# A change to a kernel

A Trainium2 kernel in raw Bass. Each change is traced through the code before it is run; then its result is given, and at the end why.

## The inputs

From the reference program:

~~~python
D_MODEL = 1024
BATCH = 1
SEQ = 256
DEPTH = 1
CHUNK = 64
Q_BLOCK = 128
EPS = 1e-6
FOX_HEADS = 4
FOX_DIM = 128
GDN_HEADS = 4
GDN_DK = 128
GDN_DV = 128
GDN_CONV = 4
SB_HEADS = 4
SB_DIM = 128
MEM_TOKENS = 256
MEM_HEADS = 4
MEM_DIM = 128
D_FF = 2816
FFN_CONV = 3
N_BRANCH = 3
FOX_W = FOX_HEADS * FOX_DIM
GDN_KW = GDN_HEADS * GDN_DK
GDN_VW = GDN_HEADS * GDN_DV
SB_W = SB_HEADS * SB_DIM
MEM_W = MEM_HEADS * MEM_DIM
IN_SPLITS = (
    FOX_W, FOX_W, FOX_W, FOX_HEADS,
    GDN_KW, GDN_KW, GDN_VW, GDN_HEADS, GDN_HEADS, GDN_VW,
    SB_W, SB_W, SB_W,
    N_BRANCH * D_MODEL,
)
N_IN = sum(IN_SPLITS)
RET_WIDTH = D_MODEL // 2
RET_HEADS = 4
RET_HEAD_DIM = RET_WIDTH // RET_HEADS
CONV_WIDTH = D_MODEL - RET_WIDTH
CONV_GROUPS = 8
CONV_K = 3
MIX_WIDTH = RET_WIDTH + CONV_WIDTH
IN_COLS = 4 * RET_WIDTH + 3 * CONV_WIDTH
CHUNK_2 = 128
ROPE_BASE = 10000.0
N_GROUPS = 8
EXPERTS_PER_GROUP = 8
N_EXPERTS = N_GROUPS * EXPERTS_PER_GROUP
TOP_K = 2
MOE_BLOCK = 128
def setup_inputs(seed=0):
    out = dict(first_inputs(seed))
    for name, value in second_inputs(seed + 1).items():
        if name != "x":
            out[name + "_2"] = value
    return out
def setup_inputs(seed=0):
    import zlib
    import numpy as np
    out = dict(_drawn_inputs(seed))
    spreads = {}
    factors = {'fox_qnorm': 5.192,
     'fox_knorm': 7.632,
     'gdn_onorm': 3.56,
     'gate_bias': 8.0,
     'norm_xq': 8.0,
     'norm_mem': 8.0,
     'mq_norm': 8.0,
     'mk_norm': 8.0,
     'ffn_conv_b': 4.565,
     'ret_gn_w_2': 5.577,
     'norm2_w_2': 3.207,
     'router_g_b_2': 8.0,
     'router_e_b_2': 8.0,
     'final_norm_w_2': 2.845}
    for name, (base, spread) in spreads.items():
        noise = np.random.default_rng([zlib.crc32(name.encode()), seed]).standard_normal(out[name].shape)
        drawn = base * np.exp(spread * noise) if base else spread * noise
        out[name] = __import__('jax').numpy.asarray(drawn.astype(out[name].dtype))
    for name, factor in factors.items():
        out[name] = (out[name] * factor).astype(out[name].dtype)
    return out
~~~

## The kernel

This version passes the check below. Parts that the changes do not touch are left out, as marked.

~~~python
from contextlib import ExitStack
import numpy as np
import concourse.bass as bass
from concourse import mybir
ALU = mybir.AluOpType
ACT = mybir.ActivationFunctionType
F32 = mybir.dt.float32
I32 = mybir.dt.int32
BF16 = mybir.dt.bfloat16
F32R = mybir.dt.float32r
AX = mybir.AxisListType.X
P = 128
T = 256
TT = T // P
D = 1024
DC = D // P
# ... lines 17 to 22 left out
GROUP = 4
NG = E // GROUP
MAXPASS = T // CAP
# ... lines 26 to 33 left out
def columns(*parts):
    at, n = {}, 0
    for name, width in parts:
        at[name] = slice(n, n + width)
        n += width
    return at, n
C1, NC1 = columns(("ident", P), ("ones", 256), ("inv1024", P), ("eps", 1), ("before", P), ("slots", CAP),
# ... lines 41 to 45 left out
SM, NSM = columns(("norm_mix", DC), ("norm_xq", DC), ("norm_mem", DC), ("norm_ffn", DC), ("norm1", DC),
                  ("norm2", DC), ("final", DC), ("fox_q", 1), ("fox_k", 1), ("gdn_o", 1), ("mq", 1), ("mk", 1),
                  ("ret_gn", H), ("gate_b", 3 * DC), ("gdn_conv", 48), ("ffn_conv", 6 * FC), ("ffn_b", 2 * FC),
                  ("conv2", 12), ("rows", 3))
UNITS = [f"{_w}{_u}" for _w in ("gq", "gk", "gv", "gz", "fq", "fk", "fv", "sq", "sk", "sv") for _u in range(2)]
for _b in "acb":
    UNITS += [f"g{_b}00", f"g{_b}01", f"o{_b}_0", f"g{_b}10", f"g{_b}11", f"o{_b}_1"]
UNITS += [f"{_w}{_u}" for _w in ("out0", "out1", "mk", "mq", "mv", "mo_") for _u in range(2)]
UNITS += ["U0", "U1"]
for _j in range(FC // 2):
# ... lines 56 to 62 stand in the diff
            if name not in sems:
                sems[name] = ctx.enter_context(nc.semaphore(name))
            return sems[name]
        WORDS = 57000
        arena_at = -(-nc.sbuf_base // 32) * 32
        arena = ctx.enter_context(nc.sbuf_tensor("arena", [P, WORDS], F32))
        psum = ctx.enter_context(nc.psum_tensor("psum", [P, 8, 512], F32))
        warm_out = ctx.enter_context(nc.sbuf_tensor("warm_out", [P, 16], F32))
        n_iter_i = ctx.enter_context(nc.sbuf_tensor("n_iter_i", [P, 1], I32))
        def half(v, w=T):
            return v.rearrange("p (a b) -> p a b", b=w)
        def placed(name, at, shape, dtype=F32):
            assert at + int(np.prod(shape)) <= WORDS, (name, at, shape)
            t = nc.alloc_sbuf_tensor_at(name, [P, *shape], dtype, offset=arena_at + 4 * at)
            return t[(slice(None),) * (1 + len(shape))]
        def rounded(name, at, *shape):
            return placed(name, at, shape, F32R)
        def carve(stage, at, *parts):
            tensors = {}
            for name, *shape in parts:
                tensors[name] = placed(f"{stage}_{name}", at, shape)
                at += int(np.prod(shape))
            return tensors, at
        A, FREE = carve("a", 0, ("gdn_qk", H, 2, T), ("gdn_v", H, T), ("kd", 2 * H, 2, P), ("k_in", 2 * H, P),
                        ("k_tail", 2 * H, P), ("eg", H, T))
        RING = FREE
        raw = carve("w", RING, ("raw", RAW, UNIT))[0]["raw"]
# ... lines 90 to 93 left out
        B, LATE = carve("all", RINGS_END, ("c1", NC1), ("sm", NSM), ("rb", 72), ("x", DC, T), ("h", DC, T), ("h_lo", DC, T),
                        ("sq", DC, T))
        c1, sm, rb, x, h, sq = (B[k] for k in ("c1", "sm", "rb", "x", "h", "sq"))
        H_AT = LATE - 3 * DC * T
        h_high, h_low = rounded("h_high", H_AT, DC, T), rounded("h_low", H_AT + DC * T, DC, T)
        AB, _ = carve("a", LATE, ("t", 2 * H, P), ("u", 2 * H, P), ("fox_q", H, T), ("fox_k", H, T), ("fox_v", TT, 512),
# ... lines 100 to 102 left out
        A["tmp"] = carve("a", _ - DC * ROWS_W, ("tmp", 512))[0]["tmp"]
        A["h"] = carve("a", LATE, ("h", DC, T))[0]["h"]
        A["lm"], A["xx"] = (half(sq[:, 4 * i:4 * i + 4, :].rearrange("p a b -> p (a b)"), P) for i in range(2))
        A["gsb"] = half(sq[:, 4:8, :].rearrange("p a b -> p (a b)"), 512)
        A["tmp2"] = carve("a", LATE, ("tmp2", 4, 512))[0]["tmp2"]
# ... lines 108 to 110 left out
        yb = rounded("yb_high", LATE + 9 * W4, H, T), rounded("yb_low", LATE + 8 * W4, H, T)
        A["mixed"] = carve("a", 0, ("mixed", DC, T))[0]["mixed"]
        mixed = rounded("mixed_high", 3 * W4, DC, T), rounded("mixed_low", 5 * W4, DC, T)
        M, _ = carve("m", LATE, ("mem", DC, T), ("hm_hi", DC, T), ("hm_lo", DC, T), ("q", H, T), ("k", H, T), ("v", TT, 512),
# ... lines 115 to 117 left out
        F, _ = carve("f", LATE + DC * T, ("y", 3, 2, T), ("sa", 3, T), ("act", 2, T), ("act_hi", 4, T), ("act_lo", 4, T),
# ... lines 119 to 122 left out
        R, _ = carve("r", LATE, ("cat", DC, T), ("q", H, T), ("k", H, T), ("kraw", H, T), ("v", TT, 512), ("qraw", H, T),
                     ("g", H, T), ("gb", H, T), ("gc", H, T), ("pt", 2, 384))
        R["c2"] = carve("r", 0, ("c2", NC2))[0]["c2"]
        cat = rounded("cat_high", LATE + 2 * W4, DC, T), rounded("cat_low", LATE + 4 * W4, DC, T)
        R_G = LATE + DC * T + 6 * W4
        R_END = -(-_ // 8) * 8
        r_gained = rounded("r_gained_high", R_G, DC, T), rounded("r_gained_low", R_END, DC, T)
        X, X_END = carve("x", LATE, ("lg", TT, 72), ("one_g", TT, 8), ("el", TT, E), ("r", TT, 64),
                     ("gate", TT, E), ("member", TT, E), ("rank", TT, E), ("htok", TT, D), ("s", TT, GROUP * CAP),
                     ("sg", TT, GROUP * P), ("xt", DC, P), ("sil", P), ("act", P), ("actT", P), ("yb", T),
                     ("scat", T), ("count", 80))
# ... lines 134 to 139 stand in the diff
            return c1[base:base + rows, s.start + lo:s.start + lo + n]
        def S_(name, i=0, base=0, rows=P):
            c = SM[name].start + i
            return sm[base:base + rows, c:c + 1]
        ident = C("ident")
        class Banks:
            def __init__(self, name, banks):
                self.banks, self.name, self.units = banks, name, {}
            def fill(self, pe, unit):
# ... lines 149 to 153 left out
                return psum[:, self.banks[b], :]
# ... lines 155 to 159 left out
            def wait(self, eng, unit):
                n = self.units[unit]
                eng.wait_ge(*self.full(unit))
                return psum[:, self.banks[n % len(self.banks)], :]
# ... lines 164 to 170 left out
        E_W, E_END = carve("e", 0, *((f"{nm}{b}", *shape) for b in range(2)
                                 for nm, shape in (("gu", (DC, 2, 512)), ("dn", (4, D)))))
        assert E_END == RINGS_END
        E_W["gu2"] = carve("e", X_END, ("gu2", DC, 2, 512))[0]["gu2"]
        E_W["dn2"] = carve("e", H_AT + DC * T, ("dn2", 4, D))[0]["dn2"]
        E_W["gu3_lo"] = carve("e", RINGS_END + C1_EARLY, ("gu3_lo", DC // 2, 2, 512))[0]["gu3_lo"]
        E_W["gu3_hi"] = carve("e", H_AT - DC * T, ("gu3_hi", DC // 2, 2, 512))[0]["gu3_hi"]
        E_W["dn3"] = carve("e", X_END + 2 * SLOT, ("dn3", 4, D))[0]["dn3"]
        expert_dn = [E_W[f"dn{j}"] for j in range(GROUP)]
# ... lines 180 to 196 left out
        NORMS = ("mix", "mem", "xq", "ffn", "n1", "n2", "final")
        def quarter(name, q):
            return 4 * NORMS.index(name) + q + 1
# ... lines 200 to 209 left out
        def _(pe):
# ... lines 211 to 218 left out
            def chunk_of(pair, *at):
                return [v[(slice(None), *at)] for v in pair]
            HI = (h_high, h_low)
            def split_input(name):
                return "input_low", lambda k: quarter(name, k // 2)
# ... lines 224 to 260 left out
            def mean_square(name, first=0, last=DC):
                ps = aux.fill(pe, f"ms_{name}") if first == 0 else psum[:, 4 + aux.units[f"ms_{name}"] % 4, :]
                for k in range(first, last):
                    pe.wait_ge(sem("squares"), quarter(name, k // 2))
# ... lines 265 to 343 left out
            def pv(name, hd, ready, pt, v):
                ps = aux.fill(pe, f"{name}{hd}")
                pe.wait_ge(sem(ready), hd + 1)
                mm(ps[:, 0:T], v[:, 0, hd * P:(hd + 1) * P], pt[:, hd % 2, 0:T], start=True, stop=False,
                   skip_group_check=True)
                aux.filled(mm(ps[:, P:T], v[:, 1, hd * P:(hd + 1) * P], pt[:, hd % 2, T:384], start=False, stop=True,
                              skip_group_check=True), f"{name}{hd}")
# ... lines 351 to 360 left out
            def sb_sums(hd):
# ... lines 362 to 367 left out
                mm(ps[:, T:384], C("tri"), lk[:, T:384], start=False, stop=True,
                   skip_group_check=True).then_inc(sem("sb_sum"), 1)
# ... lines 370 to 530 left out
            def up(c):
# ... lines 532 to 535 left out
                for g in range(2):
                    for k in range(DC):
                        chunk_ready(ready, k, seen)
                        last = product(ps[:, g, :], chunk_of(w, k, slice(g * P, (g + 1) * P)),
                                       chunk_of(f_gained if c < 2 else HI, k, slice(None)), k == 0, k == DC - 1)
# ... lines 541 to 547 left out
            def down(j):
                w = parts(f"D{j}", 2)
                ends = j == FC // 2 - 1
                steps = [(c, n) for c in range(2) for n in range(DC)]
                for c, n in sorted(steps, key=lambda step: step[1] // 2) if ends else steps:
                    if n == 0:
                        pe.wait_ge(sem("ffn_act"), 2 * j + c + 1)
                    last = product(down_ps[n // 2][:, n % 2, :], chunk_of(w, c, slice(n * P, (n + 1) * P)),
                                   chunk_of((act_high, act_low), (2 * j + c) % 4, slice(None)),
                                   j == 0 and c == 0 and n % 2 == 0, ends and c == 1, skip_group_check=True)
# ... lines 558 to 561 left out
                done[f"D{j}"] = aux.full("down3") if ends else (sem("ffn_act_used"), 2 * j + 2)
# ... lines 563 to 580 left out
            pe.wait_ge(sem("input_low"), quarter("n1", 3))
# ... lines 582 to 615 left out
            for t in range(TT):
                aux.filled(mm(router_ps[t], C("ones", 1, 0, P), rb[0:1, :], start=False, stop=True), f"router{t}")
            for t in range(TT):
                for hf in range(2):
                    ps = proj.fill(pe, f"htok{t}{hf}")
                    for i in range(4):
                        last = nc.tensor.transpose(ps[:, i * P:(i + 1) * P], h[:, 4 * hf + i, t * P:(t + 1) * P], ident)
# ... lines 623 to 630 stand in the diff
            ps = aux.fill(pe, "rank")
            mm(ps[:, 0:E], C("before"), X["member"][:, 0, :], start=True, stop=True)
            mm(ps[:, E:2 * E], C("ones", n=P), X["member"][:, 0, :], start=True, stop=False)
            mm(ps[:, E:2 * E], C("before"), X["member"][:, 1, :], start=False, stop=True)
            mm(ps[:, 2 * E:3 * E], C("ones", n=P), X["member"][:, 0, :], start=True, stop=False)
            aux.filled(mm(ps[:, 2 * E:3 * E], C("ones", n=P), X["member"][:, 1, :], start=False, stop=True), "rank")
            keep_x(2, 3)
            pe.wait_ge(sem("zeroed"), 1)
            pe.wait_ge(sem("ranked"), 1)
            pe.wait_ge(sem("n_iter"), 1)
            n_iter = pe.value_load(n_iter_i[0:1, 0:1], min_val=NG, max_val=NG * MAXPASS)
            def gate_up(i, j):
                pe.wait_ge(sem(f"gu_loaded{j}"), gu_landed(j, i))
                for k in range(DC):
                    for s in range(4):
                        last = mm(half(psum[32 * s:32 * s + 32, GU_BANK[j % 2], 0:256], P),
                                  X["xt"][:, k, CAP * j:CAP * (j + 1)],
                                  expert_gu(j, k)[:, :, s * P:(s + 1) * P], start=(k == 0), stop=(k == DC - 1))
                last.then_inc(sem("gate_up"), 1)
            with pe.Fori(0, n_iter) as i:
                pe.wait_ge(sem("placed"), i + 1)
                for c in range(DC):
                    for t in range(TT):
                        last = mm(psum[:, 4 + c // 4, (c % 4) * P:(c % 4 + 1) * P], X["htok"][:, t, c * P:(c + 1) * P],
# ... lines 655 to 660 left out
                gate_up(i, 0)
                gate_up(i, 1)
                for j in range(GROUP):
                    q = i * GROUP + (j + 1)
                    if j >= 2:
                        gate_up(i, j)
                    if j == 0:
                        pe.wait_ge(sem("places"), i + 1)
                    for t in range(TT):
                        last = nc.tensor.transpose(psum[:, 7, 256 + t * P:256 + (t + 1) * P],
                                                   X["sg"][:, t, j * P:(j + 1) * P], ident)
                    last.then_inc(sem("scatter"), 1)
                    pe.wait_ge(sem("e_act"), q)
                    nc.tensor.transpose(psum[:, GU_BANK[j % 2], 256:384], X["act"], ident).then_inc(sem("e_turned"), 1)
                    pe.wait_ge(sem("e_actT"), q)
                    pe.wait_ge(sem("scatter_kept"), q)
                    pe.wait_ge(sem(f"dn_loaded{j}"), (i + 1) * 16)
                    for c in range(4):
                        for s in range(4):
                            last = mm(psum[32 * s:32 * s + 32, 7, 0:256], X["actT"][:, CAP * c:CAP * (c + 1)],
# ... lines 681 to 699 stand in the diff
            ac = nc.scalar.activation
            def link(ins):
                chain[0] += 1
                ins.then_inc(sem("act_chain"), 1)
                act.wait_ge(sem("act_chain"), chain[0])
            warmed = [0]
            def warm(function):
                n = warmed[0]
                ac(warm_out[0:1, n:n + 1], c1[0:1, C1["eps"]], function)
                warmed[0] += 1
            def root(unit, out, n=T):
                ps = aux.wait(act, unit)[:, 0:n]
                ps = ps if n == T else half(ps)
                link(ac(out, ps, ACT.Sqrt, bias=C("eps")))
                aux.release(act, unit)
                act.sem_inc(sem("root_ready"), 1)
            def squares(name, src, ready):
                for q in range(DC // 2):
                    act.wait_ge(*ready(q))
                    ac(sq[:, 2 * q:2 * q + 2, :], src[:, 2 * q:2 * q + 2, :], ACT.Square).then_inc(sem("squares"), 1)
# ... lines 720 to 723 left out
            def gained_high(name, src, ready, gain, dst):
                for k in range(DC):
                    if k % 2 == 0:
                        act.wait_ge(*ready(k // 2))
                    ac(dst[:, k, :], src[:, k, :], ACT.Copy, scale=S_(gain, k)).then_inc(sem("gained_high"), 1)
# ... lines 729 to 738 left out
            squares("mix", x, lambda q: (sem("x_loaded"), 16))
            ahead(UNITS[0], 0)
            warm(ACT.Sqrt)
# ... lines 742 to 745 left out
            cv = lambda ch, tap: S_("gdn_conv", 4 * ch + tap)
            def conv_dst(ch):
                return A["gdn_qk"][:, ch % H, ch // H, :] if ch < 2 * H else A["gdn_v"][:, ch % H, :]
            for nm, first in (("gq", 0), ("gk", H), ("gv", 2 * H)):
                for u in range(2):
                    ps = half(proj.wait(act, f"{nm}{u}"))
                    for i in range(2):
                        ch = first + 2 * u + i
                        last = ac(conv_dst(ch), ps[:, i, :], ACT.Copy, scale=cv(ch, 3))
# ... lines 755 to 758 left out
            ac(rw[0:H, 4, :], ps[0:H, 0:T], ACT.Abs, bias=S_("rows", 0, 0, H))
            ac(rw[64:64 + H, 4, :], ps[64:64 + H, 0:T], ACT.Abs, bias=S_("rows", 2, 64, H))
            link(ac(rw[32:32 + H, 2, :], ps[32:32 + H, 0:T], ACT.Sigmoid))
            ac(rw[0:H, 4, :], rw[0:H, 4, :], ACT.Exp, scale=-1.0)
            ac(A["st"][64:64 + H, 30:31], S_("rows", 1, 64, H), ACT.Exp)
            link(ac(rw[64:64 + H, 4, :], rw[64:64 + H, 4, :], ACT.Exp, scale=-1.0))
            ac(rw[0:H, 5, :], rw[0:H, 4, :], ACT.Ln, bias=1.0)
            ac(rw[64:64 + H, 5, :], rw[64:64 + H, 4, :], ACT.Ln, bias=1.0).then_inc(sem("rows_ln"), 1)
# ... lines 767 to 772 left out
            for hd in range(H):
# ... lines 774 to 776 left out
                ac(sq[:, 2 * hd:2 * hd + 2, :], A["gdn_qk"][:, hd, :, :], ACT.Square).then_inc(sem("gdn_sq"), 1)
# ... lines 778 to 807 left out
            for hd in range(H):
                ac(sq[:, hd, :], A["fox_q"][:, hd, :], ACT.Square).then_inc(sem("fox_sq_q"), 1)
            for hd in range(H):
                ac(sq[:, H + hd, :], A["fox_k"][:, hd, :], ACT.Square).then_inc(sem("fox_sq_k"), 1)
# ... lines 812 to 832 left out
            for t in range(TT):
                ps = aux.wait(act, f"turn_k{t}")
                for hd in range(H):
                    un = t * H + hd
                    ac(A["k_in"][:, un, :], ps[:, hd * P:(hd + 1) * P], ACT.Copy, scale=A["tok"][:, t, 16 + hd:17 + hd])
                    last = ac(A["k_tail"][:, un, :], ps[:, hd * P:(hd + 1) * P], ACT.Copy,
                              scale=A["tok"][:, t, 4 + hd:5 + hd])
                aux.emptied(last, f"turn_k{t}")
                ps = aux.wait(act, f"turn_v{t}")
                for hd in range(H):
                    un = t * H + hd
                    last = ac(A["v_in"][:, un, :], ps[:, hd * P:(hd + 1) * P], ACT.Copy,
                              scale=A["tok"][:, t, 8 + hd:9 + hd])
# ... lines 846 to 848 left out
            def solve_evac(lv, t):
                ps = aux.wait(act, f"x{lv}{t}")
                for hd in range(H):
                    un = t * H + hd
                    last = ac(A["xx"][:, un, :], ps[:, hd * P:(hd + 1) * P], ACT.Copy,
                              scale=A["tok"][:, t, 8 + hd:9 + hd])
# ... lines 855 to 857 left out
            def softmax_exp(buf, st, pre, hd, spans):
                act.wait_ge(sem(f"{pre}_max"), hd + 1)
                for t, (lo, n) in enumerate(spans):
                    last = ac(buf[:, hd % 2, lo:lo + n], buf[:, hd % 2, lo:lo + n], ACT.Exp,
                              bias=st[:, 8 * (hd % 2) + 2 + t:8 * (hd % 2) + 3 + t],
                              accum_out=st[:, 8 * (hd % 2) + 4 + t:8 * (hd % 2) + 5 + t])
# ... lines 864 to 895 left out
            def sb_log(hd):
# ... lines 897 to 904 left out
                ac(w, w, ACT.Ln, bias=1.0).then_inc(sem("sb_ln"), 1)
# ... lines 906 to 909 left out
            def gates(b, hf, p):
                if hf and not p:
                    ahead(f"o{b}_0")
                ps = half(proj.wait(act, f"g{b}{hf}{p}"))
# ... lines 914 to 916 left out
                for i in range(2):
                    br = "abc".index(b)
                    last = ac(A["gsb"][:, n % 2, i * T:(i + 1) * T], ps[:, i, :], ACT.Sigmoid,
                              bias=S_("gate_b", br * DC + hf * 4 + 2 * p + i))
# ... lines 921 to 934 left out
            for hd in range(H):
                ac(sq[:, hd, :], A["gdn_v"][:, hd, :], ACT.Square).then_inc(sem("gdn_osq"), 1)
# ... lines 937 to 945 left out
            squares("mem", M["mem"], lambda q: (sem("mem_loaded"), 16))
# ... lines 947 to 986 left out
            def mem_exp(hd):
# ... lines 988 to 990 left out
                for t in range(TT):
                    last = ac(M["s"][:, hd % 2, t * T:(t + 1) * T], ps[:, t, :], ACT.Exp, bias=st[:, 2 + t:3 + t],
                              accum_out=st[:, 4 + t:5 + t])
# ... lines 994 to 1015 left out
            def tap(c):
# ... lines 1017 to 1025 left out
                for g in range(2):
                    ch = g * FC + c
                    last = ac(F["y"][:, c % 3, g, :], ps[:, g, :], ACT.Identity, bias=S_("ffn_b", ch),
                              scale=S_("ffn_conv", 3 * ch + 2))
# ... lines 1030 to 1051 left out
            warm(ACT.Sqrt)
# ... lines 1053 to 1084 left out
            for hd in range(H):
# ... lines 1086 to 1088 left out
                ac(sq[:, hd, :], R["qraw"][:, hd, :], ACT.Square).then_inc(sem("ret_d2"), 1)
            ahead("u21")
            for u in range(2):
                act.wait_ge(sem("conv_in"), u + 1)
                for i in range(2):
                    ch = 2 * u + i
                    last = ac(R["cat"][:, H + ch, :], R["gc"][:, ch, :], ACT.Copy, scale=S_("conv2", 3 * ch + 2))
# ... lines 1096 to 1112 left out
            squares("n2", x, added(3))
            warm(ACT.Sqrt)
            root("ms_n2", sq[:, 0, :])
            for t in range(TT):
                for hf in range(2):
                    ps = proj.wait(act, f"htok{t}{hf}")
                    ac(X["htok"][:, t, hf * 512:(hf + 1) * 512], ps, ACT.Copy).then_inc(sem("htok"), 1)
            warm(ACT.Exp)
            act.wait_ge(sem("group_max"), 1)
            for t in range(TT):
                last = ac(X["r"][:, t, 8:16], X["lg"][:, t, 0:8], ACT.Exp, bias=X["r"][:, t, 1:2],
                          accum_out=X["r"][:, t, 2:3])
# ... lines 1125 to 1127 left out
            warm(ACT.Silu)
            act.wait_ge(sem("n_iter"), 1)
            n_iter = act.value_load(n_iter_i[0:1, 0:1], min_val=NG, max_val=NG * MAXPASS)
            with act.Fori(0, n_iter) as i:
                act.wait_ge(sem("xt_lo"), i + 1)
                ac(X["xt"][:, 0:4, :], half(psum[:, 4, :], P), ACT.Copy).then_inc(sem("xt_lo_kept"), 1)
                for j in range(GROUP):
                    q = i * GROUP + (j + 1)
                    act.wait_ge(sem("gate_up"), q)
                    ac(X["sil"], psum[:, GU_BANK[j % 2], 0:P], ACT.Silu).then_inc(sem("e_silu"), 1)
                    act.wait_ge(sem("scatter"), q)
# ... lines 1139 to 1150 stand in the diff
            chain = [0]
            def link(ins):
                chain[0] += 1
                ins.then_inc(sem("dve_chain"), 1)
                dve.wait_ge(sem("dve_chain"), chain[0])
            roots = [0]
            def inverse_root(rs):
                roots[0] += 1
                dve.wait_ge(sem("root_ready"), roots[0])
                link(V.reciprocal(rs, rs))
            def normalise(name, src, dst, gain, parts=None):
                rs = sq[:, 0, :]
                inverse_root(rs)
                def low_part(q):
                    c = slice(2 * q, 2 * q + 2)
                    dve.wait_ge(sem("input_high"), quarter(name, q))
                    V.tensor_tensor(parts[1][:, c, :], dst[:, c, :], parts[0][:, c, :].bitcast(F32),
                                    ALU.subtract).then_inc(sem("input_low"), 1)
                for k in range(DC):
                    last = V.scalar_tensor_tensor(dst[:, k, :], src[:, k, :], S_(gain, k), rs, ALU.mult, ALU.mult)
# ... lines 1171 to 1179 left out
            def gained_low(name, src, gain, parts, k):
                dve.wait_ge(sem("gained_high"), gained(name, k))
                V.scalar_tensor_tensor(parts[1][:, k, :], src[:, k, :], S_(gain, k), parts[0][:, k, :].bitcast(F32),
# ... lines 1183 to 1202 left out
            V.tensor_scalar(A["st"][:, 24:25], S_("fox_q"), SCALE, None, ALU.mult)
# ... lines 1204 to 1206 left out
            for nm, first in (("gq", 0), ("gk", H), ("gv", 2 * H)):
                for u in range(2):
# ... lines 1209 to 1211 left out
                    for s in (1, 2, 3):
                        for i in range(2):
                            ch = first + 2 * u + i
                            o = conv_dst(ch)[:, s:T]
                            ins = V.scalar_tensor_tensor(o, ps[:, i, 0:T - s], S_("gdn_conv", 4 * ch + 3 - s), o,
# ... lines 1217 to 1228 left out
            V.tensor_scalar(rw[0:H, 4, :], ps[0:H, 0:T], S_("rows", 0, 0, H), 0.0, ALU.add, ALU.min)
            link(V.tensor_scalar(rw[64:64 + H, 4, :], ps[64:64 + H, 0:T], S_("rows", 2, 64, H), 0.0, ALU.add, ALU.max))
            V.tensor_tensor(rw[0:H, 4, :], rw[0:H, 4, :], rw[0:H, 5, :], ALU.subtract)
            link(V.tensor_tensor(rw[64:64 + H, 4, :], rw[64:64 + H, 4, :], rw[64:64 + H, 5, :], ALU.add))
            aux.emptied(V.tensor_tensor_scan(rw[0:H, 3, :], C("ones", H), rw[0:H, 4, :], 0.0, ALU.mult, ALU.add), "rows")
            link(V.tensor_scalar(rw[64:64 + H, 4, :], rw[64:64 + H, 4, :], A["st"][64:64 + H, 30:31], -1.0, ALU.mult, ALU.mult))
            dve.sem_inc(sem("fox_c"), 1)
            link(V.tensor_tensor_scan(rw[64:64 + H, 0, :], C("reset", H, base=64), rw[64:64 + H, 4, :], 0.0, ALU.mult, ALU.add))
            g4 = half(rw[64:64 + H, 0, :], CHUNK)
            V.tensor_tensor(half(rw[64:64 + H, 1, :], CHUNK),
                            g4[:, :, CHUNK - 1:CHUNK].broadcast_to([H, T // CHUNK, CHUNK]), g4,
# ... lines 1240 to 1377 left out
            def sb_keep(hd):
# ... lines 1379 to 1382 left out
                V.tensor_tensor(s, s, C("sb_neg"), ALU.mult).then_inc(sem("sb_lk"), 1)
# ... lines 1384 to 1417 left out
            for hd in range(H):
# ... lines 1419 to 1425 left out
                split(yb[0][:, hd, :], yb[1][:, hd, :], o).then_inc(sem("yb"), 1)
# ... lines 1427 to 1635 left out
            for t in range(TT):
                oh = X["one_g"][:, t, :].rearrange("p (a b) -> p a b", b=1).broadcast_to([P, 8, 8])
# ... lines 1638 to 1651 left out
            for t in range(TT):
                oh = X["one_g"][:, t, :].rearrange("p (a b) -> p a b", b=1).broadcast_to([P, 8, 8])
                ee = r[:, t, 56:64].rearrange("p (a b) -> p a b", a=1).broadcast_to([P, 8, 8])
# ... lines 1655 to 1658 left out
            link(V.tensor_scalar(X["count"][:, 8:8 + MAXPASS - 1], C("steps"), X["count"][:, 0:1], float(NG),
# ... lines 1660 to 1662 left out
            V.tensor_copy(n_iter_i[:, :], X["count"][:, 1:2]).then_inc(sem("n_iter"), 1)
# ... lines 1664 to 1666 left out
            def places(g0):
                for t in range(TT):
                    rk = X["rank"][:, t, bass.ds(g0, GROUP)]
                    last = V.tensor_tensor(half(X["s"][:, t, :], CAP),
                                           C("slots").rearrange("p (a b) -> p a b", a=1).broadcast_to([P, GROUP, CAP]),
                                           rk.rearrange("p (a b) -> p a b", b=1).broadcast_to([P, GROUP, CAP]),
                                           ALU.is_equal)
                last.then_inc(sem("placed"), 1)
            def gated(g0):
                for t in range(TT):
                    gt = X["gate"][:, t, bass.ds(g0, GROUP)]
                    s = X["s"][:, t, :].rearrange("p (a r c) -> p a r c", a=GROUP, r=1).broadcast_to([P, GROUP, 4, CAP])
                    last = V.tensor_tensor(X["sg"][:, t, :].rearrange("p (a r c) -> p a r c", a=GROUP, r=4), s,
                                           gt.rearrange("p (a r c) -> p a r c", r=1, c=1).broadcast_to([P, GROUP, 4, CAP]),
                                           ALU.mult)
                    rk = X["rank"][:, t, bass.ds(g0, GROUP)]
# ... lines 1683 to 1698 left out
            for t in range(TT):
                oh = X["one_g"][:, t, :].rearrange("p (a b) -> p a b", b=1).broadcast_to([P, 8, 8])
                ee = r[:, t, 40:48].rearrange("p (a b) -> p a b", a=1).broadcast_to([P, 8, 8])
# ... lines 1702 to 1705 left out
            dve.wait_ge(sem("n_iter"), 1)
            n_iter = dve.value_load(n_iter_i[0:1, 0:1], min_val=NG, max_val=NG * MAXPASS)
            with dve.Fori(0, n_iter) as i:
                dve.wait_ge(sem("xt_hi"), i + 1)
                V.tensor_copy(X["xt"][:, 4:8, :], half(psum[:, 5, :], P)).then_inc(sem("xt_hi_kept"), 1)
                for j in range(GROUP):
                    q = i * GROUP + (j + 1)
                    dve.wait_ge(sem("e_silu"), q)
                    V.tensor_tensor(X["act"], X["sil"], psum[:, GU_BANK[j % 2], P:2 * P], ALU.mult).then_inc(sem("e_act"), 1)
                    dve.wait_ge(sem("down"), q)
                    V.tensor_copy(X["yb"], psum[:, 7, 0:256]).then_inc(sem("e_y"), 1)
                g0 = ((i + 1) % NG) * GROUP
                dve.wait_ge(sem("places"), i + 1)
                places(g0)
# ... lines 1720 to 1729 stand in the diff
            sp.dma_start(c1[:, 0:C1_EARLY], c1_in[:, 0:C1_EARLY]).then_inc(sem("consts_loaded"), 16)
            sp.dma_start(sm, sm_in).then_inc(sem("consts_loaded"), 16)
            for n, name in enumerate(UNITS):
                if n >= RAW:
                    sp.wait_ge(*done[UNITS[n - RAW]])
                if n == 3:
                    sp.dma_start(A["rows_w"], rows_w_in).then_inc(sem("rows_w_loaded"), 16)
                    sp.dma_start(c1[:, C1_EARLY:], c1_in[:, C1_EARLY:]).then_inc(sem("late_consts_loaded"), 16)
                    sp.dma_start(rb[0:1, :], rb_in).then_inc(sem("rb_loaded"), 16)
                if name == "mk0":
                    sp.wait_ge(sem("mixed"), 4)
                    sp.dma_start(M["mem"], mem_in).then_inc(sem("mem_loaded"), 16)
                if name == "U4":
                    sp.wait_ge(*added(0)(3))
                    sp.dma_start(R["c2"], c2_in).then_inc(sem("c2_loaded"), 16)
                    sp.dma_start(X["router_w"], router_w_in).then_inc(sem("router_w_loaded"), 16)
                sp.dma_start(raw[:, place(name), :], dense_in[n]).then_inc(loaded(name)[0], 16)
            def load_part(e, at, n, dst, landed):
                sp.dma_start(dst, experts_in[bass.ds(e, 1), :, at:at + n].rearrange("a p w -> p (a w)")
# ... lines 1749 to 1755 left out
            sp.wait_ge(sem("ret_p"), H)
            load_gate_up(0, 0)
            sp.wait_ge(sem("cat"), 2 * H)
            load_gate_up(2, 2)
            load_gate_up3(3, "gu3_lo")
            sp.wait_ge(*done[UNITS[LAST - RAW + 2]])
            load_down(0, 0)
            sp.wait_ge(*done[UNITS[LAST]])
            load_gate_up(1, 1)
            load_down(1, 1)
            sp.wait_ge(sem("normed"), chunks("n2"))
            load_down(2, 2)
            sp.wait_ge(sem("x_kept"), 4)
            load_down(3, 3)
            load_gate_up3(3, "gu3_hi")
            sp.wait_ge(sem("n_iter"), 1)
            n_iter = sp.value_load(n_iter_i[0:1, 0:1], min_val=NG, max_val=NG * MAXPASS)
            with sp.Fori(1, n_iter) as i:
                for j in range(GROUP):
                    e = sp.snap((i % NG) * GROUP + j)
                    used = i * GROUP + (j - 3)
                    sp.wait_ge(sem("gate_up"), used)
                    if j < 3:
                        load_gate_up(e, j)
                    else:
                        load_gate_up3(e, "gu3_lo")
# ... lines 1782 to 1790 stand in the diff
    c1 = np.zeros((P, NC1), np.float32)
    def put(c, at, name, v):
        c[:, at[name]] = v
    put(c1, C1, "ident", np.eye(P))
    put(c1, C1, "ones", 1.0)
    put(c1, C1, "inv128", 1.0 / P)
    put(c1, C1, "inv1024", 1.0 / D)
# ... lines 1798 to 1806 left out
    same = i[:, None] // CHUNK == i[None, :] // CHUNK
    put(c1, C1, "chunk_mask", np.where(same & (i[None, :] >= i[:, None]), 0.0, NEG))
    lv = []
    for s in LEVELS:
        lv.append((i[:, None] // (2 * s) == i[None, :] // (2 * s)) & (i[:, None] // s % 2 == 0) & (i[None, :] // s % 2 == 1))
# ... lines 1812 to 1819 left out
    put(c1, C1, "eps", EPS)
    c2 = np.zeros((P, NC2), np.float32)
    hf = P // 2
    rot = np.zeros((P, P))
    rot[i[:hf] + hf, i[:hf]] = -1.0
    rot[i[:hf], i[:hf] + hf] = 1.0
    put(c2, C2, "rot", rot)
    inv = (np.float32(10000.0) ** (-np.arange(hf, dtype=np.float32) / np.float32(hf))).astype(np.float32)
    ang = (np.arange(T, dtype=np.float32)[None, :] * inv[:, None]).astype(np.float32)
# ... lines 1829 to 1833 left out
    for hd in range(H):
        lg = np.log1p(-(2.0 ** (-5.0 - hd)))
        rel = (i[None, :] - i[:, None]).astype(np.float64)
# ... lines 1837 to 1841 left out
def kernel(**inputs):
# ... lines 1843 to 1846 left out
    def chunks(v):
        return np.ascontiguousarray(v.reshape(-1, P).T)
    def tile(w):
        return w.reshape(-1, P, w.shape[1]).transpose(1, 0, 2)
# ... lines 1851 to 1854 left out
    for name, key in (("norm_mix", "norm_mix"), ("norm_xq", "norm_xq"), ("norm_mem", "norm_mem"), ("norm_ffn", "norm_ffn"),
                      ("norm1", "norm1_w_2"), ("norm2", "norm2_w_2"), ("final", "final_norm_w_2"), ("fox_q", "fox_qnorm"),
                      ("fox_k", "fox_knorm"), ("gdn_o", "gdn_onorm"), ("mq", "mq_norm"), ("mk", "mk_norm"),
                      ("ret_gn", "ret_gn_w_2"), ("gate_b", "gate_bias"), ("ffn_b", "ffn_conv_b")):
        put(name, chunks(a[key].reshape(-1)))
    for name, key in (("gdn_conv", "gdn_conv"), ("ffn_conv", "ffn_conv"), ("conv2", "conv_w_2")):
        w = a[key][0]
        put(name, w.reshape(w.shape[0], -1, P).transpose(2, 1, 0).reshape(P, -1))
# ... lines 1863 to 1877 left out
    def lay(name, w):
        dense[ORDER[name]] = tile(w).reshape(P, UNIT)
# ... lines 1880 to 1884 left out
    for bn, b in enumerate("abc"):
        for hf in range(2):
            lay_all(f"g{b}{hf}", col["gate"][:, bn * D + hf * 512:bn * D + (hf + 1) * 512], 256)
        lay_all(f"o{b}_", a[f"w_o{b}"][0], 512)
    for hf in range(2):
        lay_all(f"out{hf}", a["w_out"][0][:, hf * 512:(hf + 1) * 512], 256)
        lay_all(f"o2{hf}", wo2[:, hf * 512:(hf + 1) * 512], 256)
# ... lines 1892 to 1895 left out
    up, dn = a["w_up"][0], a["w_down"][0]
    for c in range(FC):
        lay(f"U{c}", np.concatenate([up[:, c * P:(c + 1) * P], up[:, (FC + c) * P:(FC + c + 1) * P]], 1))
    for j in range(FC // 2):
        lay(f"D{j}", dn[j * 256:(j + 1) * 256])
    for j, name in enumerate(("q2", "k2", "v2", "g2", "gb2", "gc2", "u2")):
        lay_all(name, win2[:, j * 512:(j + 1) * 512], 256)
# ... lines 1903 to 1908 stand in the diff
    ev[:, :, 0] = gub[:, :, 0:4].reshape(E, P, SLOT)
    ev[:, :, 1] = gub[:, :, 4:8].reshape(E, P, SLOT)
    ev[:, :, 2] = a["w_down_2"][0].reshape(E, 4, P, D).transpose(0, 2, 1, 3).reshape(E, P, SLOT)
    del gub
    def features(v):
        return np.ascontiguousarray(v[0].T.reshape(DC, P, T).transpose(1, 0, 2))
    nc = bacc.Bacc("TRN2", target_bir_lowering=False, num_devices=1, dynamic_dma_scratch_size=1024)
# ... lines 1916 to 1926 stand in the diff
~~~

## The check

Each version is built for the chip and then run in the instruction-level simulator with its race detector on. The run must end, and the outputs must be finite and agree with the reference within bounds. A version can fail by a data race, a semaphore race, a deadlock, NaN or inf, wrong values, a read of memory that it has not written, or a refusal by the build. The simulator fills memory that was never written with NaN and refuses most reads of bytes that still belong to an earlier tile. The race detector takes semaphore waits and drains, with what follows from them, as order. Queue order serves between TensorE's matmuls and transposes, except in the row-tile case below; on another engine it does not order a compute instruction's write after an earlier compute instruction's read, whatever the distance. It also counts as data races, when nothing orders them, two engines on one PSUM bank and 32-partition quadrant, reads included; two matmuls from different row tiles of one tiling mode into one bank and quadrant; and two Pool instructions in which different Q7 cores both read or both write the same 16 partitions, the cores being counted from each operand's start partition. A wait on an engine's compute instruction covers its earlier compute instructions. Most reads of SBUF or PSUM bytes last written under another tensor's name are refused, padding included.

## Change 1, to the kernel above

~~~diff
--- before.py
+++ after.py
@@ -56,7 +56,7 @@
     UNITS += [f"U{_c}" for _c in (2 * _j + 2, 2 * _j + 3) if _c < FC] + [f"D{_j}"]
 UNITS += [f"{_w}{_u}" for _w in ("q2", "k2", "v2", "gc2", "u2", "gb2", "g2", "o20", "o21") for _u in range(2)]
 ORDER = {name: n for n, name in enumerate(UNITS)}
-def program(nc, c1_in, c2_in, sm_in, rb_in, x_in, mem_in, dense_in, rows_w_in, router_w_in, experts_in, out):
+def program(nc, c1_in, c2_in, sm_in, rb_in, x_in, mem_in, dense_in, rows_w_in, router_w_in, final_w_in, experts_in, out):
     with ExitStack() as ctx:
         sems = {}
         def sem(name):
@@ -134,6 +134,10 @@
         X["zero"] = placed("x_zero", X_END, (P,), BF16)
         X_END += P // 2
         X["router_w"] = carve("x", X_END + 2 * SLOT, ("router_w", DC, 72))[0]["router_w"]
+        tok_w = carve("y", 0, ("w", D))[0]["w"]
+        tok_sq = carve("y", H_AT + 2 * DC * T, ("sq", 2, 512))[0]["sq"]
+        tok_out = carve("y", H_AT, ("out", TT, D))[0]["out"]
+        tok_st = X["r"].rearrange("p a b -> p (a b)")
         def C(name, rows=P, lo=0, n=None, base=0):
             s = C1[name]
             n = s.stop - s.start if n is None else n
@@ -623,8 +627,12 @@
                     proj.filled(last, f"htok{t}{hf}")
             def keep_x(*banks):
                 for b in banks:
-                    mm(psum[:, b, :], ident, x[:, 2 * b:2 * b + 2, :].rearrange("p a b -> p (a b)"), start=True, stop=False,
-                       skip_group_check=True).then_inc(sem("x_kept"), 1)
+                    t = b // 2
+                    for i in range(4):
+                        k = 4 * (b % 2) + i
+                        last = mm(psum[:, b, i * P:(i + 1) * P], x[:, k, t * P:(t + 1) * P], ident, start=(i == 0), stop=False,
+                                  skip_group_check=True)
+                    last.then_inc(sem("x_kept"), 1)
             pe.wait_ge(sem("htok"), 4)
             keep_x(0, 1)
             pe.wait_ge(sem("member"), 1)
@@ -681,19 +689,14 @@
                                       expert_dn[j][:, c, s * T:(s + 1) * T], start=(c == 0), stop=(c == 3))
                     last.then_inc(sem("down"), 1)
                     pe.wait_ge(sem("e_y"), q)
-                    for d in range(2):
-                        for s in range(4):
-                            last = mm(psum[:, s, d * T:(d + 1) * T], X["yb"][32 * s:32 * s + 32, d * P:(d + 1) * P],
-                                      X["scat"][32 * s:32 * s + 32, :], start=False, stop=False, skip_group_check=True)
+                    for t, s in ((0, 0), (0, 2), (1, 1), (1, 3), (0, 1), (0, 3), (1, 0), (1, 2)):
+                        last = mm(psum[:, 2 * t + s // 2, (s % 2) * T:(s % 2 + 1) * T],
+                                  X["scat"][32 * s:32 * s + 32, t * P:(t + 1) * P], X["yb"][32 * s:32 * s + 32, :],
+                                  start=False, stop=False, skip_group_check=True)
             for b in range(4):
                 last = mm(psum[:, b, 0:2], X["zero"][:, 0:P], X["zero"][:, 0:2], start=False, stop=True,
                           skip_group_check=True)
             last.then_inc(sem("moe_done"), 1)
-            ps = psum[:, 4, :]
-            for k in range(DC):
-                pe.wait_ge(sem("squares"), quarter("final", k // 2))
-                last = mm(ps[:, 0:T], C("inv1024"), sq[:, k, :], start=(k == 0), stop=(k == DC - 1))
-            last.then_inc(sem("ms_final"), 1)
         @block.scalar
         def _(act):
             chain = [0]
@@ -1139,12 +1142,11 @@
                     ac(X["scat"], psum[:, 7, 256:512], ACT.Copy).then_inc(sem("scatter_kept"), 1)
                     act.wait_ge(sem("e_turned"), q)
                     ac(X["actT"], psum[:, GU_BANK[j % 2], 256:384], ACT.Copy).then_inc(sem("e_actT"), 1)
+            warm(ACT.Sqrt)
             act.wait_ge(sem("moe_done"), 1)
-            for q in range(DC // 2):
-                ac(sq[:, 2 * q:2 * q + 2, :], half(psum[:, q, :]), ACT.Square).then_inc(sem("squares"), 1)
-            warm(ACT.Sqrt)
-            act.wait_ge(sem("ms_final"), 1)
-            ac(sq[:, 0, :], psum[:, 4, 0:T], ACT.Sqrt, bias=C("eps")).then_inc(sem("root_ready"), 1)
+            for t in range(TT):
+                link(ac(tok_sq, psum[:, 2 * t:2 * t + 2, :], ACT.Square, accum_out=tok_st[:, t:t + 1]))
+                ac(tok_st[:, 4 + t:5 + t], tok_st[:, t:t + 1], ACT.Sqrt, scale=1.0 / D, bias=C("eps")).then_inc(sem("root_ready"), 1)
         @block.vector
         def _(dve):
             V = nc.vector
@@ -1720,10 +1722,13 @@
                 dve.wait_ge(sem("placed"), i + 2)
                 gated(g0)
             dve.wait_ge(sem("moe_done"), 1)
-            inverse_root(sq[:, 0, :])
-            for k in range(DC):
-                V.scalar_tensor_tensor(h[:, k, :], half(psum[:, k // 2, :])[:, k % 2, :], S_("final", k), sq[:, 0, :], ALU.mult,
-                                       ALU.mult).then_inc(sem("result"), 1)
+            dve.wait_ge(sem("final_w_loaded"), 16)
+            for t in range(TT):
+                inverse_root(tok_st[:, 4 + t:5 + t])
+                for hf in range(2):
+                    c = slice(hf * 512, (hf + 1) * 512)
+                    V.scalar_tensor_tensor(tok_out[:, t, c], psum[:, 2 * t + hf, :], tok_st[:, 4 + t:5 + t], tok_w[:, c],
+                                           ALU.mult, ALU.mult).then_inc(sem("result"), 1)
         @block.sync
         def _(sp):
             sp.dma_start(x, x_in).then_inc(sem("x_loaded"), 16)
@@ -1782,9 +1787,12 @@
                         load_gate_up3(e, "gu3_hi")
                     sp.wait_ge(sem("down"), used)
                     load_down(e, j)
+            sp.wait_ge(sem("gate_up"), n_iter * GROUP - (GROUP - 1))
+            sp.dma_start(tok_w, final_w_in).then_inc(sem("final_w_loaded"), 16)
             for q in range(4):
-                sp.wait_ge(sem("result"), 2 * (q + 1))
-                sp.dma_start(out[:, 2 * q:2 * q + 2, :], h[:, 2 * q:2 * q + 2, :]).then_inc(sem("stored"), 16)
+                sp.wait_ge(sem("result"), q + 1)
+                o = (slice(None), q // 2, slice(q % 2 * 512, (q % 2 + 1) * 512))
+                sp.dma_start(out[o], tok_out[o]).then_inc(sem("stored"), 16)
             sp.wait_ge(sem("stored"), 64)
 def constants():
     i = np.arange(P)
@@ -1903,6 +1911,7 @@
     router_w = np.ascontiguousarray(tile(np.concatenate(
         [a["router_g_w_2"][0], a["router_e_w_2"][0].transpose(1, 0, 2).reshape(D, E)], 1)))
     rb = np.ascontiguousarray(np.concatenate([a["router_g_b_2"][0], a["router_e_b_2"][0].reshape(-1)])[None, :])
+    final_w = np.ascontiguousarray(np.broadcast_to(a["final_norm_w_2"].reshape(1, D), (P, D)).astype(f32))
     experts = np.empty((E, P, 3 * SLOT), f32)
     ev = experts.reshape(E, P, 3, SLOT)
     gub = np.stack([a["w_gate_2"][0], a["w_up_2"][0]], 2).reshape(E, DC, P, 1024).transpose(0, 2, 1, 3)
@@ -1916,11 +1925,11 @@
     arrays, args = {}, []
     for name, v in (("c1", c1), ("c2", c2), ("small", sm), ("router_b", rb), ("x_t", features(a["x"])),
                     ("mem_t", features(a["mem"])), ("dense", dense), ("rows_w", rows_w), ("router_w", router_w),
-                    ("experts", experts)):
+                    ("final_w", final_w), ("experts", experts)):
         arrays[name] = v
         args.append(nc.dram_tensor(name, v.shape, mybir.dt.from_np(v.dtype), kind="ExternalInput").ap())
-    args.append(nc.dram_tensor("out_t", (P, DC, T), F32, kind="ExternalOutput").ap())
+    args.append(nc.dram_tensor("out_t", (P, TT, D), F32, kind="ExternalOutput").ap())
     program(nc, *args)
     r = run_bass_kernel_spmd(nc, [arrays], core_ids=[0])
     got = r.results[0]["out_t"]
-    return np.ascontiguousarray(got.transpose(1, 0, 2).reshape(D, T).T)[None]
+    return np.ascontiguousarray(got.transpose(1, 0, 2).reshape(T, D))[None]
~~~

### Trace

1. The diff, hunk by hunk.
   - `program` gains the argument `final_w_in`.
   - New views: `tok_w` at word 0 (1024 words), `tok_sq` at H_AT+2*DC*T (1024), `tok_out` at H_AT (2048), and `tok_st`, a flat view of `X["r"]`.
   - `keep_x` seeds PSUM banks 0 to 3 token-major, with four matmuls per bank; `x_kept` still rises once per bank.
   - The scatter loop swaps its operands and takes a new order and a new bank map, `2 * t + s // 2`.
   - PE's final mean square is removed, with its waits on `squares` and its increment of `ms_final`.
   - ACT squares two banks at a time with `accum_out`, then takes Sqrt and raises `root_ready` twice.
   - DVE waits on `final_w_loaded`, then writes `tok_out` and raises `result` four times.
   - SP loads `tok_w` after a `gate_up` wait and stores four pieces.
   - The host adds `final_w`, and `out_t` becomes (P, TT, D).

2. Space and owners. With DC*T = 2048, `H_AT = LATE - 3 * DC * T` puts h at H_AT, h_lo at +2048 and sq at +4096. `tok_out` covers h exactly, and `tok_sq` is the first half of sq. `dn2` starts at H_AT+2048 with 4096 words, so it covers `tok_sq`. `gu3_hi` starts at H_AT-2048 with 4096 words, so it covers `tok_out`. Could PE still be reading these? ACT and DVE write only after `moe_done`, which the last PE matmul raises, and a wait on an engine's compute instruction covers its earlier compute instructions. That closes both. The arena does not grow.

3. `tok_w` at word 0 lies in `gu0`. SP waits for `gate_up >= n_iter * GROUP - (GROUP - 1)`. With n_iter = 16 that is 61, the increment of j = 0 in the last trip (15*4+1), the last reader of `gu0`. Earlier loads of `gu0` landed before PE read them. DVE waits for `final_w_loaded` 16 before reading `tok_w`, so the bytes are written under that name first.

4. `keep_x`, bank b: b = 0 gives t = 0, chunks 0 to 3; b = 1 gives t = 0, chunks 4 to 7; b = 2 and 3 give t = 1. Each is a transpose by identity into columns `i * P`. Does `start=(i == 0)` leave the other columns right? The Trainium skill's PSUM page states that a `first_mm` clears the bits of the whole bank on the written quadrants, and that a later matmul without it overwrites where the bit is clear. Columns 128 to 511 are clear after i = 0, so i = 1, 2, 3 overwrite and set the bits. The scatter then adds. The load into `gu3_hi`, which overlaps x, waits for `x_kept` 4, after all x reads. The seeds are sound.

5. Scatter arithmetic. The operands are `X["scat"][32s:32s+32, t*P:(t+1)*P]` (stationary, 32 by 128) and `X["yb"][32s:32s+32, :]` (moving, 32 by 256), so the output is tokens by features. Row block s holds feature columns s*256 to s*256+255, matching the four column tiles written by the down product. The output address is bank 2t + s//2, column (s%2)*256, which is the seed's layout. The values agree.

6. Scatter order by row tile. A 32-row operand starting at partition 32s runs in row tile s. Listing one trip of j as (t, s) to bank:
   - (0,0): bank 0, row tile 0.
   - (0,2): bank 1, row tile 2.
   - (1,1): bank 2, row tile 1.
   - (1,3): bank 3, row tile 3.
   - (0,1): bank 0, row tile 1.
   - (0,3): bank 1, row tile 3.
   - (1,0): bank 2, row tile 0.
   - (1,2): bank 3, row tile 2.

   The removed loop wrote `psum[:, s, ...]`, so each bank had one row tile. Now bank 0 takes row tiles 0 and 1, bank 1 takes 2 and 3, bank 2 takes 1 and 0, and bank 3 takes 3 and 2. Each output has 128 partitions, so all four quadrants are shared.

7. Does anything order the first and the fifth matmul? The columns differ (0 to 255, then 256 to 511), but the hazard is per bank and quadrant. Between them stand three matmuls in row tiles 2, 1 and 3, with no semaphore wait and no full-array matmul. The fifth follows the third in row tile 1, but nothing ties the third to the first. The PSUM page quotes the vendor that different row tiles may not access one bank at the same time and that software must synchronise them; it also records error 1004 for such writes at four or more columns, and these write 256. The TensorE page reports that matmuls start and end in program order yet overlap across row tiles, so order of ends is no separation. The check excepts row tiles from queue order, so the spacing of four is not order. The pair races in the first trip, i = 0 and j = 0, on any schedule.

8. The ends. ACT's first Square reads banks 0 and 1 after `moe_done`; `link` orders the accumulator before Sqrt. DVE reads banks 0 and 1 after `root_ready` for t = 0, while ACT may be on banks 2 and 3. DVE reaches banks 2 and 3 after the second `root_ready`, which covers ACT's reads. `tok_st` columns 0, 1, 4 and 5 lie in `X["r"]`, whose router uses precede `n_iter`. Both roots have their increments, so the removed `ms_final` and `squares` waits leave no waiter behind.

9. Stores. `result` counts 1 to 4 match the (t, hf) order, and SP's slices `q // 2` and `q % 2` match. Four DMAs give `stored` 64. The host reshapes (P, TT, D) by t then p to (T, D), which is right.

10. Weighing: memory reuse, the seed, the counts and the arithmetic close. The scatter puts two row tiles into each of banks 0 to 3 with nothing between the members of a pair, and this is certain in the first expert trip, well before the output. The forecast is a data race reported on the PSUM banks.

Verdict before the run: it fails with a data race (chance of passing: 8 in 100).

### Result

The version failed with a data race.

~~~text
PsumBankConflict: PSUM bank conflict (core 0): PE WRITE(psum) and the earlier PE WRITE(psum) both use PSUM bank 0, partitions 0-31, and nothing orders them: the earlier instruction is PE instruction #5457 and engine PE is only synchronized with PE instructions through #5456. PSUM collision: two Tensor Engine matmuls from different row tiles (stationary operands at SBUF partitions 0 and 32, tiling mode 32x128) write the same PSUM bank quadrant (partitions 0-127 and 0-127) without ordering. The PE array runs different row tiles of one tiling mode concurrently; on trn2 this is NRT error 1004 (PSUM_COLLISION) at 4 or more fp32 columns per matmul and silently wrong sums at 1-2 columns.
Prior Instruction I-6311 :  PE Matmult wait:S[e_y]>=R[PE_tmp_6287] out=[dt.float32@psum_set:[[4096, 128], [1, 256]]] in=[dt.float32@x_yb_154_set:[[256, 32], [1, 256]], dt.float32@x_scat_155_set:[[256, 32], [1, 128]]] start_tensor_calc=False stop_tensor_calc=False tile_size=(32, 128) tile_position=(0, 0) 
Current Instruction I-6315 :  PE Matmult out=[dt.float32@psum_set+256:[[4096, 128], [1, 256]]] in=[dt.float32@x_yb_154_set+8192:[[256, 32], [1, 256]], dt.float32@x_scat_155_set+8192:[[256, 32], [1, 128]]] start_tensor_calc=False stop_tensor_calc=False tile_size=(32, 128) tile_position=(32, 0) 
~~~

## Trying a fix

Steps 6 and 7 found this fault: prior I-6311, tile_position (0, 0), is the pair (0,0); current I-6315, tile_position (32, 0) at psum+256, is (0,1). Both write bank 0. The bank must follow s, with seed and readers remapped.

~~~diff
--- before.py
+++ after.py
@@ -136,5 +136,5 @@
         X["router_w"] = carve("x", X_END + 2 * SLOT, ("router_w", DC, 72))[0]["router_w"]
         tok_w = carve("y", 0, ("w", D))[0]["w"]
-        tok_sq = carve("y", H_AT + 2 * DC * T, ("sq", 2, 512))[0]["sq"]
+        tok_sq = carve("y", H_AT + 2 * DC * T, ("sq", 4, T))[0]["sq"]
         tok_out = carve("y", H_AT, ("out", TT, D))[0]["out"]
         tok_st = X["r"].rearrange("p a b -> p (a b)")
@@ -628,7 +628,6 @@
             def keep_x(*banks):
                 for b in banks:
-                    t = b // 2
                     for i in range(4):
-                        k = 4 * (b % 2) + i
+                        t, k = i // 2, 2 * b + i % 2
                         last = mm(psum[:, b, i * P:(i + 1) * P], x[:, k, t * P:(t + 1) * P], ident, start=(i == 0), stop=False,
                                   skip_group_check=True)
@@ -690,8 +689,9 @@
                     last.then_inc(sem("down"), 1)
                     pe.wait_ge(sem("e_y"), q)
-                    for t, s in ((0, 0), (0, 2), (1, 1), (1, 3), (0, 1), (0, 3), (1, 0), (1, 2)):
-                        last = mm(psum[:, 2 * t + s // 2, (s % 2) * T:(s % 2 + 1) * T],
-                                  X["scat"][32 * s:32 * s + 32, t * P:(t + 1) * P], X["yb"][32 * s:32 * s + 32, :],
-                                  start=False, stop=False, skip_group_check=True)
+                    for t in range(TT):
+                        for s in range(4):
+                            last = mm(psum[:, s, t * T:(t + 1) * T],
+                                      X["scat"][32 * s:32 * s + 32, t * P:(t + 1) * P], X["yb"][32 * s:32 * s + 32, :],
+                                      start=False, stop=False, skip_group_check=True)
             for b in range(4):
                 last = mm(psum[:, b, 0:2], X["zero"][:, 0:P], X["zero"][:, 0:2], start=False, stop=True,
@@ -1146,5 +1146,5 @@
             act.wait_ge(sem("moe_done"), 1)
             for t in range(TT):
-                link(ac(tok_sq, psum[:, 2 * t:2 * t + 2, :], ACT.Square, accum_out=tok_st[:, t:t + 1]))
+                link(ac(tok_sq, psum[:, 0:4, t * T:(t + 1) * T], ACT.Square, accum_out=tok_st[:, t:t + 1]))
                 ac(tok_st[:, 4 + t:5 + t], tok_st[:, t:t + 1], ACT.Sqrt, scale=1.0 / D, bias=C("eps")).then_inc(sem("root_ready"), 1)
         @block.vector
@@ -1726,7 +1726,9 @@
             for t in range(TT):
                 inverse_root(tok_st[:, 4 + t:5 + t])
+            for t in range(TT):
                 for hf in range(2):
                     c = slice(hf * 512, (hf + 1) * 512)
-                    V.scalar_tensor_tensor(tok_out[:, t, c], psum[:, 2 * t + hf, :], tok_st[:, 4 + t:5 + t], tok_w[:, c],
+                    V.scalar_tensor_tensor(half(tok_out[:, t, c]), psum[:, 2 * hf:2 * hf + 2, t * T:(t + 1) * T],
+                                           tok_st[:, 4 + t:5 + t], half(tok_w[:, c]),
                                            ALU.mult, ALU.mult).then_inc(sem("result"), 1)
         @block.sync
~~~

Each of banks 0 to 3 now takes row tile s alone, so queue order serves. Seeds, squares and results use the same layout. Both token halves now share all four banks, so DVE takes both roots before reading PSUM; the second `root_ready` covers ACT's reads. Counts and space stay. The remaining risk is a hidden second fault, such as a refused access pattern or an accumulator over two free dimensions; passing looks likely. Chance of passing: 84 in 100.

The patched version ran through, but was refused by a rule of the check.

~~~text
negative_wait: it waits on a semaphore against a negative constant, or a register that may be negative, for which a chip waits for ever: leave such a wait out: ['SP_tmp_10116']
~~~

### A second try, on top of the first

The bank conflict is gone and the run went through; a second fault that it hid now shows. The message names a semaphore wait on the register SP_tmp_10116. SP's only new register wait is `sp.wait_ge(sem("gate_up"), n_iter * GROUP - (GROUP - 1))`, brought by change 1. Here n_iter is 16, so the value is 64 - 3 = 61; but n_iter is loaded at run time, and likely the rule does not credit its `min_val` through the subtraction. The loop's `used` starts from i = 1 and passed before. The repair has to order the load of `tok_w` after the last reads of `gu0` with a constant count. `moe_done` 1 comes from PE's last matmul, covers those reads, and does not depend on `final_w_loaded`.

~~~diff
--- before.py
+++ after.py
@@ -1790,5 +1790,5 @@
                     sp.wait_ge(sem("down"), used)
                     load_down(e, j)
-            sp.wait_ge(sem("gate_up"), n_iter * GROUP - (GROUP - 1))
+            sp.wait_ge(sem("moe_done"), 1)
             sp.dma_start(tok_w, final_w_in).then_inc(sem("final_w_loaded"), 16)
             for q in range(4):
~~~

The wait now compares with the constant 1, so no register derived from n_iter reaches it. PE raises `moe_done` after every expert matmul, without needing the weight load, so there is no deadlock and the reuse of `gu0` stays ordered. DVE still waits for `final_w_loaded` 16. The new order only delays the load. What remains is a wrong value not yet reported, which seems unlikely since layout and counts agree. Chance of passing: 91 in 100.

The patched version passed the check.

The run confirms both patches in the simulator; the patched version was not run on a chip. The new bank layout cures the collision. The second try's "Here n_iter is 16" is not shown: 16 is the least value that `value_load` is given, so the refused count was at least 61 and could not be negative within those bounds. The second patch thus meets the check's rule and cures no hang that a chip would meet; why the check held the register to be possibly negative is inferred. Nor did the count have to be constant: the loop's register count `used` was accepted. Waiting for `moe_done` adds more order than `gu0` needs: the load now starts only after the last trip. It is the first try that puts DVE's first outputs after ACT's second Square, as their shared banks require.

## Why change 1 failed

The Trainium skill's PSUM page gives the deciding rule: different row tiles may not access one bank and quadrant at the same time, and software must keep them apart. The check does not take queue order as doing so. Before the change, `psum[:, s, d * T:(d + 1) * T]` gave each bank one row tile. The hazard is real on a chip; whether three intervening matmuls would suffice there is not run. The second refusal has its own rule: no wait on a possibly negative register.

The trace in hindsight. Steps 6 and 7 decided the first fault. Step 3's arithmetic holds, 15*4+1 being 61, but it did not ask whether the check accepts that wait, and step 10 foresaw no second fault. Step 8 is false in "whose router uses precede `n_iter`": a loop reading `r[:, t, 40:48]` is printed after the copy that raises `n_iter`. It precedes the DVE `Fori`, and those columns are apart from 0, 1, 4 and 5, so nothing fails there; the line that defines `r` is left out. The first run stopped at the scatter. The patched version's pass bears out the stores of step 9, while its seed and its norm use another bank layout than steps 4 and 8 traced.

To carry over. When matmuls whose operands fill only part of the array's rows are given a new output layout, list row tile and bank for each; two row tiles of one tiling mode in one bank and quadrant need ordering, which issue order, or matmuls in other row tiles of the same mode in between, did not give here. Check also that no wait rests on a register that may count as negative.
